# FFN output weights combined and split ahead of time and staged in DRAM; part of the FFN input-weight low halves moved to the vector engine

A Trainium2 kernel in Tile, reviewed for correctness before it was run.

## The reference

~~~python
import jax, jax.numpy as jnp
from jax import lax
import numpy as np
D_MODEL = 1024
BATCH = 1
SEQ = 1024
DEPTH = 1
CHUNK = 64
LEFT_CHUNKS = 8
BAND = (LEFT_CHUNKS + 1) * CHUNK
ATT_HEADS = 8
ATT_HEAD_DIM = 64
ATT_WIDTH = ATT_HEADS * ATT_HEAD_DIM
MAX_REL_DIST = 128
SGU_CHUNK = 128
SGU_GROUPS = 4
SGU_WIDTH = 512
SGU_GROUP_DIM = SGU_WIDTH // SGU_GROUPS
N_BRANCHES = 2
IN_WIDTH = 3 * ATT_WIDTH + 2 * SGU_WIDTH + N_BRANCHES * D_MODEL
D_FF = -(-(8 * D_MODEL) // (3 * 256)) * 256
EPS = 1e-6
kernel_name = "hybrid_chunk_attn_sgu_block"
def rmsnorm(x, g):
    xf = x.astype(jnp.float32)
    xf = xf * lax.rsqrt(jnp.mean(xf * xf, axis=-1, keepdims=True) + EPS)
    return (xf * g.astype(jnp.float32)).astype(x.dtype)
def layernorm(x, g, b):
    xf = x.astype(jnp.float32)
    mu = jnp.mean(xf, axis=-1, keepdims=True)
    var = jnp.mean(jnp.square(xf - mu), axis=-1, keepdims=True)
    y = (xf - mu) * lax.rsqrt(var + EPS) * g.astype(jnp.float32) + b.astype(jnp.float32)
    return y.astype(x.dtype)
def chunked_rel_attention(q, k, v, rel_bias):
    B, S, H, Dh = q.shape
    nc = S // CHUNK
    pad = LEFT_CHUNKS * CHUNK
    qc = q.reshape(B, nc, CHUNK, H, Dh)
    kp = jnp.pad(k, ((0, 0), (pad, 0), (0, 0), (0, 0)))
    vp = jnp.pad(v, ((0, 0), (pad, 0), (0, 0), (0, 0)))
    band_idx = jnp.arange(nc)[:, None] * CHUNK + jnp.arange(BAND)[None, :]
    kb = kp[:, band_idx]
    vb = vp[:, band_idx]
    scores = jnp.einsum('bcqhd,bckhd->bhcqk', qc, kb).astype(jnp.float32) * (Dh ** -0.5)
    q_pos = pad + jnp.arange(CHUNK)
    k_pos = jnp.arange(BAND)
    rel = jnp.clip(q_pos[:, None] - k_pos[None, :], -MAX_REL_DIST, MAX_REL_DIST) + MAX_REL_DIST
    bias = rel_bias.astype(jnp.float32)[:, rel]
    scores = scores + bias[None, :, None, :, :]
    key_chunk = jnp.arange(nc)[:, None] - LEFT_CHUNKS + (k_pos // CHUNK)[None, :]
    valid = key_chunk >= 0
    scores = jnp.where(valid[None, None, :, None, :], scores, jnp.float32(-1e30))
    probs = jax.nn.softmax(scores, axis=-1).astype(v.dtype)
    out = jnp.einsum('bhcqk,bckhd->bcqhd', probs, vb)
    return out.reshape(B, S, H * Dh)
def spatial_gating(u, v, ln_g, ln_b, w_s, b_s):
    B, S, _ = v.shape
    ng = S // SGU_CHUNK
    v = layernorm(v, ln_g, ln_b)
    vg = v.reshape(B, ng, SGU_CHUNK, SGU_GROUPS, SGU_GROUP_DIM)
    causal = jnp.tril(jnp.ones((SGU_CHUNK, SGU_CHUNK), dtype=bool))
    w = jnp.where(causal[None], w_s, jnp.zeros_like(w_s))
    mixed = jnp.einsum('gts,bnsgd->bntgd', w, vg) + b_s.T[None, None, :, :, None]
    return u * mixed.reshape(B, S, SGU_WIDTH)
def setup_inputs(seed: int = 0) -> dict:
    key = jax.random.key(seed)
    ks = jax.random.split(key, 16)
    f32 = jnp.float32
    def nrm(k, shape, scale):
        return jax.random.normal(k, shape, f32) * scale
    x = nrm(ks[0], (BATCH, SEQ, D_MODEL), 1.0)
    norm_mix = 1.0 + nrm(ks[1], (DEPTH, D_MODEL), 0.02)
    w_in = nrm(ks[2], (DEPTH, D_MODEL, IN_WIDTH), D_MODEL ** -0.5)
    att_rel_bias = nrm(ks[3], (DEPTH, ATT_HEADS, 2 * MAX_REL_DIST + 1), 0.1)
    sgu_norm_gain = 1.0 + nrm(ks[4], (DEPTH, SGU_WIDTH), 0.02)
    sgu_norm_bias = nrm(ks[5], (DEPTH, SGU_WIDTH), 0.02)
    sgu_w = nrm(ks[6], (DEPTH, SGU_GROUPS, SGU_CHUNK, SGU_CHUNK), 0.5 * SGU_CHUNK ** -0.5)
    sgu_b = 1.0 + nrm(ks[7], (DEPTH, SGU_GROUPS, SGU_CHUNK), 0.02)
    w_br_att = nrm(ks[8], (DEPTH, ATT_WIDTH, D_MODEL), ATT_WIDTH ** -0.5)
    w_br_sgu = nrm(ks[9], (DEPTH, SGU_WIDTH, D_MODEL), SGU_WIDTH ** -0.5)
    b_gate = nrm(ks[10], (DEPTH, N_BRANCHES, D_MODEL), 0.02)
    w_out = nrm(ks[11], (DEPTH, D_MODEL, D_MODEL), D_MODEL ** -0.5)
    norm_ffn = 1.0 + nrm(ks[12], (DEPTH, D_MODEL), 0.02)
    w_ffn_in = nrm(ks[13], (DEPTH, D_MODEL, 2 * D_FF), D_MODEL ** -0.5)
    w_ffn_out = nrm(ks[14], (DEPTH, D_FF, D_MODEL), D_FF ** -0.5)
    norm_final = 1.0 + nrm(ks[15], (D_MODEL,), 0.02)
    return {"x": x, "norm_mix": norm_mix, "w_in": w_in, "att_rel_bias": att_rel_bias,
            "sgu_norm_gain": sgu_norm_gain, "sgu_norm_bias": sgu_norm_bias,
            "sgu_w": sgu_w, "sgu_b": sgu_b, "w_br_att": w_br_att, "w_br_sgu": w_br_sgu,
            "b_gate": b_gate, "w_out": w_out, "norm_ffn": norm_ffn,
            "w_ffn_in": w_ffn_in, "w_ffn_out": w_ffn_out, "norm_final": norm_final}
def reference(x, norm_mix, w_in, att_rel_bias, sgu_norm_gain, sgu_norm_bias, sgu_w, sgu_b,
              w_br_att, w_br_sgu, b_gate, w_out, norm_ffn, w_ffn_in, w_ffn_out, norm_final):
    B, S, D = x.shape
    h = x
    for l in range(DEPTH):
        xn = rmsnorm(h, norm_mix[l])
        proj = xn @ w_in[l]
        q, k, v, u, vs, gate_logits = jnp.split(
            proj, np.cumsum([ATT_WIDTH, ATT_WIDTH, ATT_WIDTH, SGU_WIDTH, SGU_WIDTH]).tolist(), axis=-1)
        q = q.reshape(B, S, ATT_HEADS, ATT_HEAD_DIM)
        k = k.reshape(B, S, ATT_HEADS, ATT_HEAD_DIM)
        v = v.reshape(B, S, ATT_HEADS, ATT_HEAD_DIM)
        att = chunked_rel_attention(q, k, v, att_rel_bias[l])
        sgu = spatial_gating(jax.nn.gelu(u), jax.nn.gelu(vs), sgu_norm_gain[l], sgu_norm_bias[l],
                             sgu_w[l], sgu_b[l])
        br_att = att @ w_br_att[l]
        br_sgu = sgu @ w_br_sgu[l]
        gates = jax.nn.sigmoid(gate_logits.reshape(B, S, N_BRANCHES, D) + b_gate[l])
        merged = gates[:, :, 0] * br_att + gates[:, :, 1] * br_sgu
        h = h + merged @ w_out[l]
        hn = rmsnorm(h, norm_ffn[l])
        g, up = jnp.split(hn @ w_ffn_in[l], 2, axis=-1)
        h = h + (jax.nn.silu(g) * up) @ w_ffn_out[l]
    return rmsnorm(h, norm_final)
_first_inputs = setup_inputs
def setup_inputs(seed=0):
    import zlib
    import numpy as np
    out = dict(_first_inputs(seed))
    spreads = {}
    factors = {'norm_mix': 5.586,
     'att_rel_bias': 22.663,
     'sgu_norm_gain': 62.274,
     'sgu_norm_bias': 56.36,
     'sgu_b': 23.324,
     'b_gate': 8.0,
     'norm_ffn': 17.117,
     'norm_final': 8.203}
    for name, (base, spread) in spreads.items():
        noise = np.random.default_rng([zlib.crc32(name.encode()), seed]).standard_normal(out[name].shape)
        drawn = base * np.exp(spread * noise) if base else spread * noise
        out[name] = __import__('jax').numpy.asarray(drawn.astype(out[name].dtype))
    for name, factor in factors.items():
        out[name] = (out[name] * factor).astype(out[name].dtype)
    return out
_narrow_inputs = setup_inputs
def setup_inputs(seed=0):
    out = dict(_narrow_inputs(seed))
    wider = {'att_rel_bias': 4.12,
     'sgu_norm_gain': 3.64,
     'sgu_norm_bias': 3.61,
     'sgu_b': 3.26,
     'norm_final': 3.22}
    for name, times in wider.items():
        mean = out[name].mean()
        out[name] = (mean + times * (out[name] - mean)).astype(out[name].dtype)
    return out
_drawn_inputs = setup_inputs
def setup_inputs(seed=0):
    import zlib
    import numpy as np
    out = dict(_drawn_inputs(seed))
    spreads = {}
    factors = {}
    for name, (base, spread) in spreads.items():
        noise = np.random.default_rng([zlib.crc32(name.encode()), seed]).standard_normal(out[name].shape)
        drawn = base * np.exp(spread * noise) if base else spread * noise
        out[name] = __import__('jax').numpy.asarray(drawn.astype(out[name].dtype))
    for name, factor in factors.items():
        out[name] = (out[name] * factor).astype(out[name].dtype)
    return out
~~~

## The kernel before

This version passed the check below.

Parts that the change does not touch are left out, as marked.

~~~python
from contextlib import ExitStack
from itertools import chain
import numpy as np
import concourse.bass as bass
import concourse.tile as tile
from concourse import mybir
from concourse._compat import with_exitstack
from concourse.masks import make_identity
F32 = mybir.dt.float32
F32R = mybir.dt.float32r
AF = mybir.ActivationFunctionType
OP = mybir.AluOpType
P = 128
D = 1024
S = 1024
KB = D // P
HALF = 512
NT = S // P
HEADS = 8
DH = 64
PAIRS = HEADS // 2
BANDT = 5
GROUPS = 4
DFF = 2816
FB = DFF // P
PARTS = 3
LAST = FB - 6 * PARTS
TAKE_F = (0, 2, 1, 2, 0, 2, 3, 2, 2, 4, 2, 1)
TAKE_G = (0, 2, 1, 1, 1, 3, 2, 2, 2, 2, 2, 1, 1, 1, 1, 1, 1, 2, 1, 1, 2, 0, 3)
EARLY = (0, 0, 0, 2, 2, 0, 0)
POOL_LO = (0, 2, 6)
SUMS = (0, 0, 1, 2, 2, 2, 0, 1, 3, 3, 1, 0, 1, 0, 0, 0, 0, 0, 0, 0)
LAZY = (0, 0, 1, 1, 1, 1, 1, 1, 1, 1, 1, 1, 1, 1, 1, 1, 1, 1, 1, 1)
TAKE = (2, 2, 1, 1, 1, 1, 1, 1, 1, 1, 1, 1, 1, 1, 1, 1, 1, 1, 1, 1)
LOW_G = ((0, 1, 1, 1, 0, 1, 0, 1, 1, 1, 0, 1, 0, 1, 1, 1, 0, 1, 0, 1, 1), (1, 0, 0, 0, 0, 1, 1, 0, 1, 0, 0, 1, 0, 0, 1, 0, 1, 1, 0, 0, 1))
SHARES = (((4, 5), (4, 4)), ((4, 3), (4, 4)), ((4, 3), (6, 4)), ((4, 4), (3, 3)))
WAKE = 18
SUM_AT, SPREAD_AT = 12, 8
EPS = 1e-6
NEG = -1e30
GELU_A = 0.044715
GELU_C = 0.7978845608028654
@with_exitstack
def encoder_block(ctx: ExitStack, tc: tile.TileContext, xT, w_in, w_v, w_vs, w_att, w_sgu, w_out,
                  w_ffn_in, w_ffn_out, rel, sgu_wT, sgu_rows, sgu_b, vecs, out):
    nc = tc.nc
    PSUM = bass.MemoryType.PSUM
    const = ctx.enter_context(tc.tile_pool(name="const", bufs=1))
    slots = ctx.enter_context(tc.tile_pool(name="slots", bufs=36))
    wpool = ctx.enter_context(tc.tile_pool(name="wpool", bufs=2))
    tmps = ctx.enter_context(tc.tile_pool(name="tmps", bufs=4))
    small = ctx.enter_context(tc.tile_pool(name="small", bufs=4))
    dram = ctx.enter_context(tc.tile_pool(name="dram", bufs=1, space=bass.MemoryType.DRAM))
    mixer = ctx.enter_context(ExitStack())
    more = mixer.enter_context(tc.tile_pool(name="more", bufs=4))
    ps_d = ctx.enter_context(tc.tile_pool(name="ps_d", bufs=2, space=PSUM))
    banks = ctx.enter_context(ExitStack())
    ps_w = banks.enter_context(tc.tile_pool(name="ps_w", bufs=1, space=PSUM))
    ctx.enter_context(tc.manual_schedule())
    def slot(name, shape=(P, S), dt=F32, pool=slots):
        return pool.tile(list(shape), dt, name=name, tag="slot")
    def tmp(name):
        return tmps.tile([P, HALF], F32, name=name, tag="tmp")
    halves = (slice(0, HALF), slice(HALF, S))
    psum = {"wide": ps_w, "dense": [(ps_d, "dense", 2)], "n": 0}
    def dense_ps(name):
        pools = psum["dense"]
        psum["n"] += 1
        pool, tag, bufs = pools[psum["n"] % len(pools)]
        return pool.tile([P, HALF], F32, name=name, tag=tag, bufs=bufs)
    def wide_ps(name, tag, shape=(P, S)):
        if psum["wide"] is None:
            return dense_ps(name)
        return psum["wide"].tile(list(shape), F32, name=name, tag=tag, bufs=1 + (tag == "v"))
    units = []
    def block(name, src, cols, keep=None, lo_engine=None):
        units.append(dict(name=name, src=src, cols=cols, keep=keep, lo_engine=lo_engine))
        return units[-1]
    state = {"dma": 0, "split": 0, "current": None, "due": None}
    def two_slots(name, pool=slots):
        return [slot(f"{name}_{part}", dt=F32R, pool=pool) for part in ("hi", "lo")]
    def hi_lo_slot(name):
        t = slot(name, (P, 2, HALF), F32R)
        return t[:, 0], t[:, 1]
    def weight_parts(name, pool=wpool):
        return [pool.tile([P, D], F32R, name=f"{name}_{part}", tag=part) for part in ("hi", "lo")]
    def dma_to(n):
        while state["dma"] < min(n, len(units)):
            u = units[state["dma"]]
            u["raw"] = wpool.tile([P, u["cols"]], F32, name=u["name"] + "_raw", tag="raw")
            nc.sync.dma_start(u["raw"], u["src"])
            state["dma"] += 1
    def split_unit(step):
        u = units[state["split"]]
        dma_to(state["split"] + 1)
        u["hi"], u["lo"] = (u["keep"] or weight_parts)(u["name"])
        u["hi"], u["lo"] = u["hi"][:, :u["cols"]], u["lo"][:, :u["cols"]]
        for a in range(0, u["cols"], step):
            hi, lo, raw = (u[part][:, a:min(a + step, u["cols"])] for part in ("hi", "lo", "raw"))
            nc.scalar.copy(hi, raw)
            yield 1
            (u["lo_engine"] or nc.gpsimd).tensor_tensor(out=lo, in0=raw, in1=hi.bitcast(F32), op=OP.subtract)
            yield 1
        state["split"] += 1
        state["current"] = None
    def split_to(n):
        while state["split"] < min(n, len(units)):
            drain(state["current"] or split_unit(D))
    def split_some():
        if state["current"] is None and state["split"] < min(state["due"], len(units)):
            state["current"] = split_unit(HALF)
        if state["current"] is not None:
            next(state["current"], 0)
    def split_soon(n):
        if state["due"] is None:
# ... lines 116 to 118 left out
    def begin(u):
        n = units.index(u)
        split_to(n + 1)
        dma_to(n + 3)
        split_soon(n + 2)
    def split(dst, src, lo_engine=None):
        hi, lo = dst
        nc.scalar.copy(hi, src)
        (lo_engine or nc.gpsimd).tensor_tensor(out=lo, in0=src, in1=hi.bitcast(F32), op=OP.subtract)
    def passes(u, k, rhs):
        hi, lo = rhs
        wh, wl = u["hi"][:, k * P:(k + 1) * P], u["lo"][:, k * P:(k + 1) * P]
        return ((wh, hi), (wh, lo), (wl, hi))
    def half_unit(u, rhs, s, ps):
        kc = len(rhs)
        for k in range(kc):
            for i, (w, x) in enumerate(passes(u, k, rhs[k])):
                nc.tensor.matmul(ps, w, x[:, s], start=k == 0 and i == 0, stop=k == kc - 1 and i == 2)
                yield
    def put_low(low):
        engine, lo, src, hi = low.pop(0)
        engine.tensor_tensor(out=lo, in0=src, in1=hi, op=OP.subtract)
    def multiply(ps, weights, blocks, first):
        wh, wl = weights
        last = len(blocks) - 1
        for k, (hi, lo) in enumerate(blocks):
            ws = slice(k * P, (k + 1) * P)
# ... lines 146 to 155 left out
    def dense(u, rhs, evac):
        begin(u)
        for half in range(2):
# ... lines 159 to 165 left out
            if ops is not None:
                pending.append(ops)
    def take(gen, n):
        for _ in range(n):
            if next(gen, 0) == 0:
                return
    def drain(*gens):
        for g in gens:
            for _ in g:
# ... lines 175 to 191 left out
    vec = const.tile([P, 40], F32, name="vec")
    nc.sync.dma_start(vec, vecs)
    g_mix, g_ffn, g_fin, b_gate = vec[:, 0:8], vec[:, 8:16], vec[:, 16:24], vec[:, 24:40]
    ident = const.tile([P, P], F32, name="ident")
    make_identity(nc, ident)
    ones = const.tile([P, 1], F32, name="ones")
    nc.gpsimd.memset(ones, 1.0)
    minus_half = const.tile([P, NT], F32, name="minus_half")
    nc.gpsimd.memset(minus_half, -0.5)
    def inverse_rms(name, ss, n):
        a = small.tile([P, n], F32, name=name + "_a", tag="rms_a")
        y = small.tile([P, n], F32, name=name + "_y", tag="rms_y")
        t = small.tile([P, n], F32, name=name + "_t", tag="rms_t")
# ... lines 205 to 221 left out
    acc = slot("acc")
    def load_x(k, parts=1):
        x.append(slot(f"x{k}"))
        xg.append((slot(f"xh{k}", dt=F32R), slot(f"xl{k}", dt=F32R)))
# ... lines 226 to 240 left out
    def load_first(c0, c1):
        s = slice(c0 * P, c1 * P)
        for u in (qw[0], kw[0]):
            if c0 == 0:
                for part in ("raw", "hi", "lo"):
                    u[part] = wpool.tile([P, D], F32 if part == "raw" else F32R, name=u["name"] + part, tag=part)
# ... lines 247 to 253 left out
    warm = small.tile([P, 1], F32, name="warm", tag="warm", bufs=1)
    nc.scalar.activation(warm, ones, AF.Square)
    POOL_SQUARES = (2, 3)
# ... lines 257 to 295 left out
    rstd_tok = const.tile([P, NT], F32, name="rstd_tok")
# ... lines 297 to 355 left out
    def load_bias(h):
        b = apool.tile([P, band], F32, name=f"bias{h}", tag="bias", bufs=3)
# ... lines 358 to 366 left out
    def scores(i):
# ... lines 368 to 381 left out
        p = apool.tile([P, band], F32, name=f"p{i}", tag="p")
        low, tot, inv = (small.tile([P, 1], F32, name=f"{n}{i}", tag=n) for n in ("low", "tot", "inv"))
# ... lines 384 to 395 left out
    def turn(i):
# ... lines 397 to 402 left out
        if t % 2 == 0:
            pairs[h] = apool.tile([P, 2, band], F32R, name=f"pth{i}", tag="pth")
        hi = pairs[h][:, t % 2]
        lo = apool.tile([P, band], F32R, name=f"ptl{i}", tag="ptl")
# ... lines 407 to 443 left out
    def put_values(i):
# ... lines 445 to 450 left out
        low = apool.tile([P, 2 * P], F32, name=f"low{i}", tag="low", bufs=1)[:DH]
# ... lines 452 to 497 left out
    with tc.tile_pool(name="apool", bufs=2) as apool:
# ... lines 499 to 542 left out
    late = mixer.enter_context(tc.tile_pool(name="late", bufs=6))
# ... lines 544 to 550 left out
    def gate_values():
# ... lines 552 to 556 left out
        agg = small.tile([P, NT, 2], F32, name="agg", tag="agg", bufs=1)
        scale = small.tile([P, NT], F32, name="lnr", tag="lnr", bufs=1)
        rest = {}
        def gelu_end(t):
            y = vh[t // 2][:, t % 2]
            drain(rest.pop(t)(y))
            stats = small.tile([P, 6], F32, name=f"stats{t}", tag="stats")
            nc.vector.bn_stats(stats, y)
            nc.vector.bn_aggr(agg[:, t], stats)
        def deviations(t0, n):
            a, s = (small.tile([P, n], F32, name=f"ln{x}{t0}", tag=f"ln{x}") for x in "as")
# ... lines 568 to 732 left out
    ps_f = ctx.enter_context(tc.tile_pool(name="ps_f", bufs=6, space=PSUM))
# ... lines 734 to 741 left out
    def load_gate(b, j, half=None):
        if j < KB:
# ... lines 744 to 747 left out
            else:
                t = wpool.tile([P, D], F32, name=f"wg{b}_{j}", tag="raw")
                nc.sync.dma_start(t, src)
                raws_m[b, j, 0], raws_m[b, j, 1] = (t[:, s] for s in halves)
    def prepare_m(n):
        while state_m["next"] < min(n, len(order_m)):
# ... lines 754 to 757 left out
            a11, a12, a21, a22 = (raws_m.get((b, j, half)) for b in range(2) for half in range(2))
            def combine(dst, op, x, y):
                nc.vector.tensor_tensor(out=dst, in0=x, in1=y, op=op)
                return dst
            if p == "6":
                live_m[j]["s3"] = combine(late.tile([P, HALF], F32, name=f"s3_{j}", tag="s3", bufs=1), OP.subtract, a11, a21)
# ... lines 764 to 783 left out
    def collect_m(i):
# ... lines 785 to 800 left out
        if p == "1":
            e["s"] = of_branch(1, j - 1, 0) if j < 3 else late.tile([P, HALF], F32, name=f"p1_{j}", tag="p1", bufs=1)
# ... lines 803 to 855 left out
    def load_w(j):
        pool = wpool if j in (0, 2) else fpool if j in (4, 6) else None
        raws_w[j] = slot(f"wo{j}") if pool is None else pool.tile([P, D], F32, name=f"wo{j}", tag="raw")
        nc.sync.dma_start(raws_w[j], w_out[j])
    def combine_w(r):
        (a11, a12), (a21, a22) = ([raws_w[2 * r + row][:, s] for s in halves] for row in range(2))
        kept_w[r] = slot(f"wo_s{r}", (P, 2, HALF))
        s1, s4 = (kept_w[r][:, n] for n in range(2))
        minus_w[r] = combine(f"wo_s3_{r}", OP.subtract, a11, a21)
        yield 1
        nc.vector.tensor_tensor(out=s1, in0=a21, in1=a22, op=OP.add)
        yield 1
        minus(a11, s1, a11)
        yield 1
        minus(s4, a12, a11)
        yield 1
    def prepare_w(n):
        while state_w["next"] < min(n, len(order_w)):
            i = state_w["next"]
            p, r = order_w[i]
            if i % 2 == 0:
                parts_w[i // 2] = two_slots(f"wo_{i}") if i == 2 else weight_parts(f"wo_{i}", wpool if i // 2 % 4 < 2 else fpool)
            a11, a12 = (raws_w[2 * r][:, s] for s in halves)
            src = {"1": lambda: a11, "2": lambda: a12, "6": lambda: a11, "7": lambda: minus_w[r],
                   "4": lambda: raws_w[2 * r + 1][:, halves[1]], "5": lambda: kept_w[r][:, 0],
                   "3": lambda: kept_w[r][:, 1]}[p]()
            c = slice(i % 2 * HALF, (i % 2 + 1) * HALF)
            split([x[:, c] for x in parts_w[i // 2]], src, nc.vector if i % 2 else None)
            state_w["next"] += 1
    drain(ending)
    ending = other_operands_m()
    right_w, banks_w = {}, {}
    def operands_w():
        low, tiles = [], {}
        def put_w(name, k, src):
            if k % 2 == 0:
                tiles[name] = [slot(f"{name}w{x}{k}", (P, 2, HALF), F32R) for x in "hl"]
            hi, lo = (t[:, k % 2] for t in tiles[name])
            right_w.setdefault(name, []).append((hi, lo))
            nc.scalar.copy(hi, src)
            low.append((nc.gpsimd if k == 2 and name != "t2" else nc.vector, lo, src, hi.bitcast(F32)))
            if len(low) > 1:
                put_low(low)
        def m(half, k):
            return of_branch(0, half, k)
        for k in range(4):
            t2 = late.tile([P, HALF], F32, name=f"t2_{k}", tag="s3", bufs=1) if k == 0 else tmp(f"t2_{k}")
# ... lines 903 to 907 left out
        for name, half, k0 in (("t3", 1, 0), ("t4", 0, 4), ("t1", 0, 0), ("b22", 1, 4)):
            for k in range(4):
                put_w(name, k, m(half, k0 + k))
                yield 1
        put_low(low)
    others_w = operands_w()
    for i, (p, j) in enumerate(order_m):
# ... lines 915 to 920 left out
        if j == KB - 1:
            take(others_w, EARLY["1625734".index(p)])
        product_m(i)
        for g in pending[:]:
            if next(g, 0) == 0:
                pending.remove(g)
        g = collect_m(i)
        if next(g, 0):
            pending.append(g)
        take(ending, (4, 3, 3, 3, 2, 2)[i] if i < 6 else 0)
    while pending:
        for g in pending[:]:
            if next(g, 0) == 0:
                pending.remove(g)
    mixer.close()
    ffn = ctx.enter_context(ExitStack())
    fpool = ffn.enter_context(tc.tile_pool(name="fpool", bufs=2))
    def ftmp(name):
        return fpool.tile([P, HALF], F32, name=name, tag="ftmp", bufs=6)
    h = []
    h_dram = dram.tile([KB, P, S], F32, name="h_dram")
    act_dram = dram.tile([FB, P, S], F32, name="act_dram")
    def add_squares(acc, x, first, engine):
        if first:
            nc.scalar.activation(acc, x, AF.Square)
            return
        q = tmp("sq")[:, :x.shape[1]]
        nc.scalar.activation(q, x, AF.Square)
        engine.tensor_tensor(out=acc, in0=acc, in1=q, op=OP.add)
    def residual(j):
        if j < KB:
            h.append(slot(f"h{j}"))
            nc.sync.dma_start(h[j], xT[j * P:(j + 1) * P, :])
    def operand(name):
        return [[slot(f"{name}{part}{i}", (P, 2, HALF), F32R) for i in range(2)] for part in "hl"]
    def put(name, k, src, lo_engine):
        split([x[k // 2][:, k % 2] for x in right[name]], src, lo_engine)
    right = {}
    exact = [slot(f"exact{i}", (P, 2, HALF)) for i in range(KB // 2)]
    def normed(k, s, bc, dst):
        nc.vector.scalar_tensor_tensor(dst, h[k][:, s], g_ffn[:, k:k + 1], bc, op0=OP.mult, op1=OP.mult)
    AHEAD = 4
    order = [("1", 0)] + [x for f in range(1, AHEAD) for x in (("1", f), ("2", f - 1))] + [("2", AHEAD - 1)]
    for f in range(FB):
        order += [("5", f)] * (f == 0 or f >= AHEAD) + [("6", f), ("3", f), ("7", f)]
        if f + 1 < AHEAD:
            order += [("5", f + 1), ("4", f)]
        elif f + 1 < FB:
            order += [("1", f + 1), ("4", f), ("2", f + 1)]
        else:
            order += [("4", f)]
    raws, sums, parts, state_f = {}, {}, {}, {"next": 0}
    def load_raw(f, i):
        name = f"f{'gu'[i]}{f}"
        pool = (fpool, wpool)[i if f < 2 else 1 - f % 2]
        t = slot(name) if 2 <= f < AHEAD else pool.tile([P, D], F32, name=name, tag="raw")
        nc.sync.dma_start(t, w_ffn_in[i * FB + f])
        raws.setdefault(f, []).append(t)
    def load_pair(f):
        if f < FB:
            load_raw(f, 0)
            load_raw(f, 1)
    def combine(name, op, x, y):
        t = fpool.tile([P, HALF], F32, name=name, tag="sum", bufs=3)
        nc.vector.tensor_tensor(out=t, in0=x, in1=y, op=op)
        return t
    def prepare_to(n):
        while state_f["next"] < min(n, len(order)):
            i = state_f["next"]
            p, f = order[i]
            if i % 2 == 0:
                parts[i // 2] = weight_parts(f"w{i}", (fpool, fpool, wpool, wpool)[i // 2 % 4])
            (g0, g1), (u0, u1) = ((x[:, :HALF], x[:, HALF:]) for x in (raws[f][0], raws[f][-1]))
            if p == "5":
                src = sums["s1"] = combine(f"s1_{f}", OP.add, u0, u1)
            elif p == "6":
                src = sums["s2"] = combine(f"s2_{f}", OP.subtract, sums["s1"], g0)
            elif p == "3":
                src = combine(f"s4_{f}", OP.subtract, g1, sums["s2"])
            elif p == "7":
                src = combine(f"s3_{f}", OP.subtract, g0, u0)
            else:
                src = {"1": g0, "2": g1, "4": u1}[p]
            c = slice(i % 2 * HALF, (i % 2 + 1) * HALF)
            split([x[:, c] for x in parts[i // 2]], src)
            if (p, f) == ("7", 1):
                load_pair(5)
            if p == "4" and (f == 1 or f > 3):
                load_pair(4 if f == 1 else f + 2)
            state_f["next"] += 1
    acc = [ftmp("acc0"), ftmp("acc1")]
    right_w.update(b11=first_half[:4], b21=first_half[4:])
    lazy = []
    def finish_row(j, half, first=False, last=False):
        x = h[j][:, halves[half]]
        if first:
            nc.scalar.activation(acc[half], x, AF.Square)
        else:
            q = tmp("sq")
            nc.scalar.activation(q, x, AF.Square)
            if last:
                do_lazy(99)
            lazy.append(lambda: (nc.vector if last else nc.gpsimd).tensor_tensor(out=acc[half], in0=acc[half], in1=q, op=OP.add))
            if last:
                do_lazy(99)
        if half:
            nc.sync.dma_start(h_dram[j], h[j])
    def do_lazy(n):
        for _ in range(min(n, len(lazy))):
            lazy.pop(0)()
    def add_to(j, half, x, engine=nc.vector):
        dst = h[j][:, halves[half]]
        engine.tensor_tensor(out=dst, in0=dst, in1=x, op=OP.add)
    def collect_w(i):
# ... lines 1035 to 1037 left out
        if p == "1":
            x = ftmp(f"p1w{r}")
            nc.scalar.copy(x, ps)
            for row, half in ((1, 0), (0, 1), (1, 1)):
                lazy.append(lambda j=2 * r + row, half=half: add_to(j, half, x, nc.gpsimd))
        elif p == "2":
            add_to(2 * r, 0, ps)
            finish_row(2 * r, 0, r == 0)
        elif p == "6":
            add_to(2 * r, 1, ps)
        elif p == "7":
            add_to(2 * r + 1, 1, ps)
        elif p == "4":
            add_to(2 * r + 1, 0, ps)
            finish_row(2 * r + 1, 0, last=r == 3)
        elif p == "5":
            add_to(2 * r + 1, 1, ps)
            finish_row(2 * r + 1, 1, r == 0)
# ... lines 1056 to 1064 left out
    def first_operands(k):
# ... lines 1066 to 1068 left out
        normed(k, halves[0], bc, blk)
        put(("b11", "b21")[k // 4], k % 4, blk, nc.gpsimd if k in POOL_LO else nc.vector)
    AHEAD_W = [3] * 14 + [5] * 14
    combining = chain(*(combine_w(r) for r in range(4)))
    STAGE = order_w.index(("5", 0))
    for i, (p, r) in enumerate(order_w):
# ... lines 1075 to 1083 left out
        if n == 3:
            for f in range(AHEAD):
                load_raw(f, 0)
        if n == 6:
# ... lines 1088 to 1095 left out
        if n == 1:
            ps2 = dense_ps("bc2_0")
            spread(cols, ps2, 4)
            bc = ftmp("bc")
            nc.scalar.copy(bc, ps2)
        collect_w(i)
        take(combining, SUMS[i] if i < 20 else 0)
        do_lazy(LAZY[i] if i < 20 else 1)
        take(others_w, TAKE[i] if i < 20 else 9)
        for k in ((), (0,), (1,), (2,), (3,), (4,), (5,), (6, 7))[n] if n >= 0 else ():
            first_operands(k)
    live = {}
    def product(i):
        p, f = order[i]
        e = live.setdefault(f, {})
        name, first = bank_of[p]
        if first:
            e[name] = dense_ps(f"{name}_{f}")
        multiply(e[name], [x[:, i % 2 * HALF:(i % 2 + 1) * HALF] for x in parts[i // 2]],
                 [[x[k // 2][:, k % 2] for x in right[moving[p]]] for k in range(4)], first)
        if i % 2:
            del parts[i // 2]
    def store_act(f, half, x):
        nc.sync.dma_start(act_dram[f][:, halves[half]], x)
    def collect(i):
        p, f = order[i]
        e = live[f]
        if p == "1":
            if f < 2:
                e["sg"] = [ftmp(f"p1_{f}"), ftmp(f"g0_{f}")]
            else:
                t = slot(f"sg{f}", (P, 2, HALF))
                e["sg"] = [t[:, 0], t[:, 1]]
            nc.scalar.copy(e["sg"][0], e["c1"])
        elif p == "2":
            nc.scalar.activation(e["sg"][1], e["c1"], AF.Silu)
        elif p == "5":
            e["p15"] = ftmp(f"p15_{f}")
            nc.scalar.copy(e["p15"], e["c3"])
            nc.gpsimd.tensor_tensor(out=e["p15"], in0=e["p15"], in1=e["sg"][0], op=OP.add)
        elif p == "6":
            e["g"] = tmp(f"g{f}")
            nc.vector.tensor_tensor(out=e["g"], in0=e["c2"], in1=e["sg"][0], op=OP.add)
        elif p == "3":
            nc.vector.tensor_tensor(out=e["g"], in0=e["c3"], in1=e["g"], op=OP.add)
            nc.scalar.activation(e["g"], e["g"], AF.Silu)
        elif p == "7":
            u = tmp(f"u1_{f}")
            nc.vector.tensor_tensor(out=u, in0=e["c2"], in1=e["p15"], op=OP.add)
            nc.vector.tensor_tensor(out=u, in0=u, in1=e["g"], op=OP.mult)
            store_act(f, 1, u)
        else:
            u = tmp(f"u0_{f}")
            nc.vector.tensor_tensor(out=u, in0=e["c2"], in1=e["sg"][0], op=OP.add)
            nc.vector.tensor_tensor(out=u, in0=u, in1=e["sg"][1], op=OP.mult)
            store_act(f, 0, u)
            del live[f]
# ... lines 1153 to 1157 left out
    def other_operands(bc):
        low = []
        def put_later(name, k, src):
            hi, lo = (x[k // 2][:, k % 2] for x in right[name])
            nc.scalar.copy(hi, src)
            low.append((nc.vector if k % 2 else nc.gpsimd, lo, src, hi.bitcast(F32)))
            if len(low) > 1:
                put_low(low)
        fill(b12, "b12")
        fill(t12, "t12")
        right["t1"] = operand("t1")
        for k in range(4):
            normed(k, halves[1], bc, at(b12, k))
            nc.vector.tensor_tensor(out=at(t12, k), in0=at(b12, k), in1=at(exact, k), op=OP.subtract)
            put_later("t1", k, at(t12, k))
            yield 1
        fill(b22, "b22f")
        right["t2"] = operand("t2")
        for k in range(4):
            normed(4 + k, halves[1], bc, at(b22, k))
            nc.vector.tensor_tensor(out=at(t12, k), in0=at(b22, k), in1=at(t12, k), op=OP.subtract)
            put_later("t2", k, at(t12, k))
            yield 1
        right["b22"] = operand("b22")
        for k in range(4):
            put_later("b22", k, at(b22, k))
            yield 1
        for name, tiles, x, y in (("t3", b12, b22, b12), ("t4", exact[2:], exact[2:], t12)):
            right[name] = operand(name)
            for k in range(4):
                nc.vector.tensor_tensor(out=at(tiles, k), in0=at(x, k), in1=at(y, k), op=OP.subtract)
                put_later(name, k, at(tiles, k))
                yield 1
        put_low(low)
    others = iter(())
    last_pair = order.index(("4", FB - 2))
    for i in range(last_pair - 5):
        prepare_to(i + 4)
        product(i)
        collect(i)
        if i == 0:
            load_raw(2, 1)
            load_raw(3, 1)
            cols = inverse_rms("rms2_1", sum_features("ss2_1", acc[1], 4), 4)
        if i == 1:
            bc = dense_ps("bc2_1")
            spread(cols, bc, 4)
            others = other_operands(bc)
        take(others, TAKE_F[i] if i < len(TAKE_F) else 2)
    order_g = [(0, r, p) for p, r in (("1", 0), ("1", 1), ("1", 2), ("2", 0), ("1", 3), ("2", 1), ("2", 2), ("2", 3))]
    order_g += [(c, r, p) for c in range(PARTS) for r in range(4) for p in ("1652734" if c else "65734")]
    fo = [block(f"fo{j}", w_ffn_out[j][:, PARTS * 6 * P:], LAST * P, keep=hi_lo_slot,
                lo_engine=nc.vector if j == 1 else None) for j in range(KB)]
    staged, right_g, act = {}, {}, {}
    W3 = 3 * P
    def stage_act(f):
        staged[f] = slot(f"stage{f}")
        nc.sync.dma_start(staged[f], act_dram[f])
    def operands_g(c):
        low = []
        one, two = ([staged.pop(6 * c + 3 * i + k) for k in range(3)] for i in range(2))
        x = {n: [t[:, halves[h]] for t in ts] for n, ts, h in
             (("b11", one, 0), ("b12", one, 1), ("b21", two, 0), ("b22", two, 1))}
        x.update(t1=x["b11"], t2=x["b11"], t3=x["b12"], t4=x["b21"])
        sums = dict(t1=("b12", "b11"), t2=("b22", "t1"), t3=("b22", "b12"), t4=("b21", "t2"))
        n = 0
        for name in ("b11", "t1", "t2", "b21", "t3", "b22", "t4") if c else ("b11", "b21", "t1", "t2", "t3", "b22", "t4"):
            right_g[c, name] = []
            for k in range(3):
                src = x[name][k]
                if name in sums:
                    y, z = (x[m][k] for m in sums[name])
                    nc.vector.tensor_tensor(out=src, in0=y, in1=z, op=OP.subtract)
                hi, lo = hi_lo_slot(f"{name}_{c}_{k}")
                right_g[c, name].append((hi, lo))
                nc.scalar.copy(hi, src)
                low.append((nc.vector if LOW_G[min(c, 1)][n] else nc.gpsimd, lo, src, hi.bitcast(F32)))
                n += 1
                if len(low) > 1:
                    put_low(low)
                yield 1
        put_low(low)
    rows_g, parts_g, sums_g, state_g = {}, {}, {}, {"next": 0}
    def load_rows(n):
        c, r = n // 4, n % 4
        if c < PARTS:
            rows_g[c, r] = []
            for j in (2 * r, 2 * r + 1):
                t = slot(f"fo{c}_{j}") if r % 2 or n == 2 else wpool.tile([P, D], F32, name=f"fo{c}_{j}", tag="raw")
                nc.sync.dma_start(t[:, :2 * W3], w_ffn_out[j][:, c * 2 * W3:(c + 1) * 2 * W3])
                rows_g[c, r].append(t)
    def prepare_g(n):
        while state_g["next"] < min(n, len(order_g)):
            i = state_g["next"]
            c, r, p = order_g[i]
            s_g = sums_g.setdefault(r, {})
            (a11, a12), (a21, a22) = ((t[:, :W3], t[:, W3:2 * W3]) for t in rows_g[c, r])
            def combine(name, op, x, y):
                t = tmp(f"{name}_{i}")[:, :W3]
                nc.vector.tensor_tensor(out=t, in0=x, in1=y, op=op)
                return t
            if p == "6":
                s_g["s1"] = combine("s1", OP.add, a21, a22)
                src = s_g["s2"] = combine("s2", OP.subtract, s_g["s1"], a11)
            elif p == "3":
                src = combine("s4", OP.subtract, a12, s_g["s2"])
            elif p == "7":
                src = combine("s3", OP.subtract, a11, a21)
            else:
                src = {"1": a11, "2": a12, "4": a22, "5": s_g.get("s1")}[p]
            t = wpool.tile([P, D], F32R, name=f"g{i}", tag=("hi", "lo")[i % 2])
            parts_g[i] = t[:, :W3], t[:, HALF:HALF + W3]
            split(parts_g[i], src)
            if p == "4":
                load_rows(4 * c + r + 2 if c else {0: 4, 3: 5}.get(r, 4 * PARTS))
            state_g["next"] += 1
    banks_g = {}
    def product_g(i):
        c, r, p = order_g[i]
        name, first = bank_of[p]
        if first:
            banks_g[name, r] = dense_ps(f"{name}_{c}_{r}")
        multiply(banks_g[name, r], parts_g.pop(i), right_g[c, moving[p]], first)
    def collect_g(i):
        c, r, p = order_g[i]
        if p == "1" and c == 0:
            nc.scalar.copy(first_g[:, r], banks_g["c1", r])
            return
        name, row, half = {"1": ("c1", None, None), "2": ("c1", 0, 0), "5": ("c3", 1, 1), "3": ("c3", 0, 1),
                           "6": ("c2", 0, 1), "7": ("c2", 1, 1), "4": ("c2", 1, 0)}[p]
        dst = first_g[:, r] if p == "1" else h[2 * r + row][:, halves[half]]
        nc.vector.tensor_tensor(out=dst, in0=dst, in1=banks_g[name, r], op=OP.add)
        if p == "4" and c == PARTS - 1:
            for row, half in ((0, 1), (1, 1), (1, 0)):
                dst = h[2 * r + row][:, halves[half]]
                nc.gpsimd.tensor_tensor(out=dst, in0=dst, in1=first_g[:, r], op=OP.add)
    def split_act(f):
        act[f] = two_slots(f"act{f}")
        split(act[f], staged.pop(f), nc.vector)
    coming = iter(())
    for i in range(last_pair - 5, len(order)):
        f = i - last_pair + 5
        if f < 6:
            stage_act(f)
        if order[i] == ("5", FB - 1):
            coming = operands_g(0)
            load_rows(0)
            load_rows(1)
            load_rows(2)
        prepare_to(i + 5)
        product(i)
        collect(i)
        take(coming, 2 if order[i] in (("5", FB - 1), ("6", FB - 1), ("3", FB - 1)) else 1)
        if order[i] == ("6", FB - 1):
            prepare_g(1)
            load_rows(3)
        if order[i] == ("7", FB - 1):
            prepare_g(3)
            product_g(0)
    prepare_g(4)
    ffn.close()
    gpool = ctx.enter_context(tc.tile_pool(name="gpool", bufs=1))
    h_all = gpool.tile([P, KB, S], F32, name="h_all", tag="h")
    h = [h_all[:, j] for j in range(KB)]
    first_g = gpool.tile([P, 4, HALF], F32, name="first_g", tag="first")
    for j in range(0, KB, 2):
        nc.sync.dma_start(h_all[:, j:j + 2], h_dram[j:j + 2].rearrange("k p t -> p k t"))
    later = [i for i in range(8) if order_g[i][2] == "2"]
    for i, (c, r, p) in enumerate(order_g):
        n = i - 28 * c
        prepare_g(i + 4)
        if i:
            product_g(i)
        if i not in later:
            collect_g(i)
        if n == i and 12 <= i < 16:
            collect_g(later[i - 12])
        f = n - (5 if c else 8)
        if 0 <= f < 6 and 6 * (c + 1) + f < FB:
            stage_act(6 * (c + 1) + f)
        if c + 1 < PARTS:
            if n == (12 if c else 14):
                coming = operands_g(c + 1)
        elif n in (12, 15, 18, 21):
            split_act(6 * PARTS + (n - 12) // 3)
        take(coming, TAKE_G[i] if i < len(TAKE_G) else 1)
        if i == len(order_g) - 4:
            split_to(units.index(fo[0]) + 1)
    act = [act[f] for f in range(6 * PARTS, FB)]
    acc = slot("acc3")
    begin(fo[0])
    token_parts = ((0, 512), (512, 768), (768, 1024))
    squares = {}
    def finish(i):
# ... lines 1352 to 1362 left out
        spread(cols, ps, n)
        rstd = tmp(f"rstd3_{i}")[:, :b - a]
        nc.scalar.copy(rstd, ps)
        yield 1
        for j in range(KB):
            pool = j % 3 == 2
            (nc.gpsimd if pool else nc.vector).tensor_tensor(
                out=h[j][:, s], in0=h[j][:, s], in1=rstd if pool else ps, op=OP.mult)
            if j in (0, 2, 5, 7):
                j0 = {0: 0, 2: 1, 5: 3, 7: 6}[j]
                rows = out[j0 * P:(j + 1) * P, s]
                nc.sync.dma_start(rows.rearrange("(k p) t -> p k t", p=P), h_all[:, j0:j + 1, s])
            yield 1
    end = iter(())
    for i, (a, b) in enumerate(token_parts):
        s = slice(a, b)
        for j in range(KB):
            ps = dense_ps(f"last{i}_{j}")[:, :b - a]
            drain(half_unit(fo[j], act, s, ps))
            if i == 0 and j + 1 < KB:
                begin(fo[j + 1])
            nc.vector.tensor_tensor(out=h[j][:, s], in0=h[j][:, s], in1=ps, op=OP.add)
            if 1 < j:
                nc.vector.tensor_tensor(out=acc[:, s], in0=acc[:, s], in1=squares[i], op=OP.add)
            squares[i] = tmp(f"sq3_{i}_{j}")[:, :b - a] if j else acc[:, s]
            nc.scalar.activation(squares[i], h[j][:, s], AF.Square)
            nc.scalar.activation(h[j][:, s], h[j][:, s], AF.Copy, scale=g_fin[:, j:j + 1])
            if i:
                take(end, {2: 1, 4: 2, 5: 2, 6: 1}.get(j, 0))
        drain(end)
        end = finish(i)
    drain(end)
def _blocks(w):
    k, n = w.shape[0] // P, w.shape[1] // P
# ... lines 1397 to 1399 left out
def kernel(**inputs):
# ... lines 1401 to 1405 left out
    arrays = {
# ... lines 1407 to 1413 left out
        "w_ffn_in": _blocks(a["w_ffn_in"][0]),
        "w_ffn_out": _blocks(a["w_ffn_out"][0]),
        "rel": a["att_rel_bias"][0][:, far],
        "sgu_wT": a["sgu_w"][0].transpose(2, 0, 1),
# ... lines 1418 to 1424 left out
    aps = {n[3:]: nc.dram_tensor(n, v.shape, mybir.dt.from_np(v.dtype), kind="ExternalInput").ap()
           for n, v in arrays.items()}
    out = nc.dram_tensor("out", (D, S), F32, kind="ExternalOutput").ap()
# ... lines 1428 to 1432 left out
~~~

## The change

The FFN-out phase used to load, combine and split its Strassen weights while its own matmuls ran. Now a generator, `weights_g`, does this during the FFN-in phase from trip `MAKE_FROM`, writes each ready high/low pair to `g_dram`, and leaves `prepare_g` with a single load per product into six rotating `wpool` buffers. To relieve GpSimd, the low halves of FFN-in products "1", "2", "4" and "7" go to the vector engine, issued one item late so that vector does not wait on the scalar copy. The product "5" evacuation becomes a single vector add out of PSUM.

~~~diff
--- before.py
+++ after.py
@@ -28,8 +28,10 @@
 TAKE_F = (0, 2, 1, 2, 0, 2, 3, 2, 2, 4, 2, 1)
 TAKE_G = (0, 2, 1, 1, 1, 3, 2, 2, 2, 2, 2, 1, 1, 1, 1, 1, 1, 2, 1, 1, 2, 0, 3)
 EARLY = (0, 0, 0, 2, 2, 0, 0)
 POOL_LO = (0, 2, 6)
+VECTOR_LO = "1247"
+MAKE_FROM = 15
 SUMS = (0, 0, 1, 2, 2, 2, 0, 1, 3, 3, 1, 0, 1, 0, 0, 0, 0, 0, 0, 0)
 LAZY = (0, 0, 1, 1, 1, 1, 1, 1, 1, 1, 1, 1, 1, 1, 1, 1, 1, 1, 1, 1)
 TAKE = (2, 2, 1, 1, 1, 1, 1, 1, 1, 1, 1, 1, 1, 1, 1, 1, 1, 1, 1, 1)
 LOW_G = ((0, 1, 1, 1, 0, 1, 0, 1, 1, 1, 0, 1, 0, 1, 1, 1, 0, 1, 0, 1, 1), (1, 0, 0, 0, 0, 1, 1, 0, 1, 0, 0, 1, 0, 0, 1, 0, 1, 1, 0, 0, 1))
@@ -968,9 +970,9 @@
         elif f + 1 < FB:
             order += [("1", f + 1), ("4", f), ("2", f + 1)]
         else:
             order += [("4", f)]
-    raws, sums, parts, state_f = {}, {}, {}, {"next": 0}
+    raws, sums, parts, state_f, low_f = {}, {}, {}, {"next": 0}, []
     def load_raw(f, i):
         name = f"f{'gu'[i]}{f}"
         pool = (fpool, wpool)[i if f < 2 else 1 - f % 2]
         t = slot(name) if 2 <= f < AHEAD else pool.tile([P, D], F32, name=name, tag="raw")
@@ -1001,9 +1003,16 @@
                 src = combine(f"s3_{f}", OP.subtract, g0, u0)
             else:
                 src = {"1": g0, "2": g1, "4": u1}[p]
             c = slice(i % 2 * HALF, (i % 2 + 1) * HALF)
-            split([x[:, c] for x in parts[i // 2]], src)
+            hi, lo = (x[:, c] for x in parts[i // 2])
+            nc.scalar.copy(hi, src)
+            while low_f:
+                put_low(low_f)
+            if f >= AHEAD and p in VECTOR_LO:
+                low_f.append((nc.vector, lo, src, hi.bitcast(F32)))
+            else:
+                nc.gpsimd.tensor_tensor(out=lo, in0=src, in1=hi.bitcast(F32), op=OP.subtract)
             if (p, f) == ("7", 1):
                 load_pair(5)
             if p == "4" and (f == 1 or f > 3):
                 load_pair(4 if f == 1 else f + 2)
@@ -1130,10 +1139,9 @@
         elif p == "2":
             nc.scalar.activation(e["sg"][1], e["c1"], AF.Silu)
         elif p == "5":
             e["p15"] = ftmp(f"p15_{f}")
-            nc.scalar.copy(e["p15"], e["c3"])
-            nc.gpsimd.tensor_tensor(out=e["p15"], in0=e["p15"], in1=e["sg"][0], op=OP.add)
+            nc.vector.tensor_tensor(out=e["p15"], in0=e["c3"], in1=e["sg"][0], op=OP.add)
         elif p == "6":
             e["g"] = tmp(f"g{f}")
             nc.vector.tensor_tensor(out=e["g"], in0=e["c2"], in1=e["sg"][0], op=OP.add)
         elif p == "3":
@@ -1188,9 +1196,50 @@
                 nc.vector.tensor_tensor(out=at(tiles, k), in0=at(x, k), in1=at(y, k), op=OP.subtract)
                 put_later(name, k, at(tiles, k))
                 yield 1
         put_low(low)
+    order_g = [(0, r, p) for p, r in (("1", 0), ("1", 1), ("1", 2), ("2", 0), ("1", 3), ("2", 1), ("2", 2), ("2", 3))]
+    order_g += [(c, r, p) for c in range(PARTS) for r in range(4) for p in ("1652734" if c else "65734")]
+    W3 = 3 * P
+    g_dram = dram.tile([len(order_g), P, 2 * W3], F32, name="g_dram")
+    def weights_g():
+        late_lo = []
+        def finish_lo():
+            for n, t, src in late_lo:
+                nc.vector.tensor_tensor(out=t[:, W3:2 * W3], in0=src, in1=t[:, :W3].bitcast(F32), op=OP.subtract)
+                nc.sync.dma_start(g_dram[n], t[:, :2 * W3].bitcast(F32))
+            late_lo.clear()
+        for c in range(PARTS):
+            for r in range(4):
+                rows = [slot(f"fo{c}_{j}") for j in (2 * r, 2 * r + 1)]
+                for t, j in zip(rows, (2 * r, 2 * r + 1)):
+                    nc.sync.dma_start(t[:, :2 * W3], w_ffn_out[j][:, c * 2 * W3:(c + 1) * 2 * W3])
+                yield 1
+                yield 1
+                finish_lo()
+                yield 1
+                (a11, a12), (a21, a22) = ((t[:, :W3], t[:, W3:2 * W3]) for t in rows)
+                kept = slot(f"gs{c}_{r}", (P, 2, HALF))
+                s1, s3 = (kept[:, n, :W3] for n in range(2))
+                for p in "1725634":
+                    if p == "7":
+                        nc.vector.tensor_tensor(out=s3, in0=a11, in1=a21, op=OP.subtract)
+                    elif p == "5":
+                        nc.vector.tensor_tensor(out=s1, in0=a21, in1=a22, op=OP.add)
+                    elif p == "6":
+                        nc.vector.tensor_tensor(out=a11, in0=s1, in1=a11, op=OP.subtract)
+                    elif p == "3":
+                        nc.vector.tensor_tensor(out=a12, in0=a12, in1=a11, op=OP.subtract)
+                    src = {"1": a11, "2": a12, "4": a22, "5": s1, "6": a11, "7": s3, "3": a12}[p]
+                    n = order_g.index((c, r, p))
+                    t = slot(f"g{n}", dt=F32R)
+                    nc.scalar.copy(t[:, :W3], src)
+                    finish_lo()
+                    late_lo.append((n, t, src))
+                    yield 1
+        finish_lo()
     others = iter(())
+    making = weights_g()
     last_pair = order.index(("4", FB - 2))
     for i in range(last_pair - 5):
         prepare_to(i + 4)
         product(i)
@@ -1203,14 +1252,14 @@
             bc = dense_ps("bc2_1")
             spread(cols, bc, 4)
             others = other_operands(bc)
         take(others, TAKE_F[i] if i < len(TAKE_F) else 2)
-    order_g = [(0, r, p) for p, r in (("1", 0), ("1", 1), ("1", 2), ("2", 0), ("1", 3), ("2", 1), ("2", 2), ("2", 3))]
-    order_g += [(c, r, p) for c in range(PARTS) for r in range(4) for p in ("1652734" if c else "65734")]
+        if i >= MAKE_FROM:
+            take(making, 1)
+    drain(making)
     fo = [block(f"fo{j}", w_ffn_out[j][:, PARTS * 6 * P:], LAST * P, keep=hi_lo_slot,
                 lo_engine=nc.vector if j == 1 else None) for j in range(KB)]
     staged, right_g, act = {}, {}, {}
-    W3 = 3 * P
     def stage_act(f):
         staged[f] = slot(f"stage{f}")
         nc.sync.dma_start(staged[f], act_dram[f])
     def operands_g(c):
@@ -1236,41 +1285,15 @@
                 if len(low) > 1:
                     put_low(low)
                 yield 1
         put_low(low)
-    rows_g, parts_g, sums_g, state_g = {}, {}, {}, {"next": 0}
-    def load_rows(n):
-        c, r = n // 4, n % 4
-        if c < PARTS:
-            rows_g[c, r] = []
-            for j in (2 * r, 2 * r + 1):
-                t = slot(f"fo{c}_{j}") if r % 2 or n == 2 else wpool.tile([P, D], F32, name=f"fo{c}_{j}", tag="raw")
-                nc.sync.dma_start(t[:, :2 * W3], w_ffn_out[j][:, c * 2 * W3:(c + 1) * 2 * W3])
-                rows_g[c, r].append(t)
+    parts_g, state_g = {}, {"next": 0}
     def prepare_g(n):
         while state_g["next"] < min(n, len(order_g)):
             i = state_g["next"]
-            c, r, p = order_g[i]
-            s_g = sums_g.setdefault(r, {})
-            (a11, a12), (a21, a22) = ((t[:, :W3], t[:, W3:2 * W3]) for t in rows_g[c, r])
-            def combine(name, op, x, y):
-                t = tmp(f"{name}_{i}")[:, :W3]
-                nc.vector.tensor_tensor(out=t, in0=x, in1=y, op=op)
-                return t
-            if p == "6":
-                s_g["s1"] = combine("s1", OP.add, a21, a22)
-                src = s_g["s2"] = combine("s2", OP.subtract, s_g["s1"], a11)
-            elif p == "3":
-                src = combine("s4", OP.subtract, a12, s_g["s2"])
-            elif p == "7":
-                src = combine("s3", OP.subtract, a11, a21)
-            else:
-                src = {"1": a11, "2": a12, "4": a22, "5": s_g.get("s1")}[p]
-            t = wpool.tile([P, D], F32R, name=f"g{i}", tag=("hi", "lo")[i % 2])
-            parts_g[i] = t[:, :W3], t[:, HALF:HALF + W3]
-            split(parts_g[i], src)
-            if p == "4":
-                load_rows(4 * c + r + 2 if c else {0: 4, 3: 5}.get(r, 4 * PARTS))
+            t = wpool.tile([P, D], F32R, name=f"g{i}", tag=("raw", "hi", "lo")[i % 3])
+            nc.sync.dma_start(t[:, :2 * W3].bitcast(F32), g_dram[i])
+            parts_g[i] = t[:, :W3], t[:, W3:2 * W3]
             state_g["next"] += 1
     banks_g = {}
     def product_g(i):
         c, r, p = order_g[i]
@@ -1300,18 +1323,14 @@
         if f < 6:
             stage_act(f)
         if order[i] == ("5", FB - 1):
             coming = operands_g(0)
-            load_rows(0)
-            load_rows(1)
-            load_rows(2)
         prepare_to(i + 5)
         product(i)
         collect(i)
         take(coming, 2 if order[i] in (("5", FB - 1), ("6", FB - 1), ("3", FB - 1)) else 1)
         if order[i] == ("6", FB - 1):
             prepare_g(1)
-            load_rows(3)
         if order[i] == ("7", FB - 1):
             prepare_g(3)
             product_g(0)
     prepare_g(4)
@@ -1324,9 +1343,9 @@
         nc.sync.dma_start(h_all[:, j:j + 2], h_dram[j:j + 2].rearrange("k p t -> p k t"))
     later = [i for i in range(8) if order_g[i][2] == "2"]
     for i, (c, r, p) in enumerate(order_g):
         n = i - 28 * c
-        prepare_g(i + 4)
+        prepare_g(i + 6)
         if i:
             product_g(i)
         if i not in later:
             collect_g(i)
~~~

## The check

The check is the build for the chip, then a run in the instruction-level simulator with its race detector on. The run must end, and the outputs must be finite and agree with the reference within bounds. The ways it can end:

A. it passes
B. a data race: two accesses to the same memory (SBUF, PSUM or DRAM) that nothing orders, a PSUM bank conflict among them
C. a semaphore race: a wait that different increments can meet, or an increment or clear that is not ordered with a wait and can change what the wait sees
D. deadlock or hang: instructions wait on each other for ever, whether the build finds the cycle, the simulator stops, or the run times out
E. NaN or inf turns up in an output or on the way
F. wrong values: finite, but they differ from the reference by more than the check allows
G. a read of memory that was never written or still holds another tile's data, or an access out of bounds
H. the build refuses the kernel: no space, an operand or instruction that the hardware rules do not allow, or a check of the builder such as low-precision accumulation
I. the chip stops the program with an error

## The review, before the run

**Deferred low halves in `prepare_to` (least trust).** Item i writes its high half at once. With `f >= AHEAD and p in VECTOR_LO` its low half is only queued, by `low_f.append(...)`. The sole consumer is `while low_f: put_low(low_f)`, which runs after the scalar copy of the next prepared item.

- In mid-stream this is sound. `prepare_to(i + 4)` has prepared item i+3, so everything through i+2 is flushed before `product(i)`.
- `order` has 22 × 7 = 154 items and ends with `order += [("4", f)]`, so item 153 is ("4", 21). 21 >= 4 and "4" is in "1247", so its low half is queued.
- At i = 149, `prepare_to(154)` prepares item 153. Every later call finds `state_f["next"] == len(order)`, so the loop body never runs again.
- Neither the second FFN loop, `prepare_g` nor the code after the loop touches `low_f`. By contrast, `weights_g` ends with `finish_lo()` and `operands_g` with `put_low(low)`.
- Item 153 is odd, so it owns columns 512–1023 of `parts[76]`, taken from `fpool` since 76 % 4 = 0. Item 152's low half is flushed while 153 is prepared, so the low tile has a slot and its first half is valid.
- The second half is never written. `product(153)` multiplies by that low part in the third pass over each of four k blocks. The slot came from an earlier `lo` tile of `fpool` (`parts[72]` or `parts[73]`), so the bytes belong to an earlier tile.

**Slots.** At i = 15 there are live 28 operand tiles, `fg2 fu2 fg3 fu3`, `sg2` and `sg3`, 34 in all; two row tiles make 36.

- At i = 18 `fg2` is free and `g0` takes its place.
- At i = 19 the first write of `gs0_0` needs a 37th slot and the next g tile a 38th. `fu2` is released only by item 23, prepared at i = 20.
- With strict program order on every engine this is a slot deadlock at build: the scalar copy of `s3` would sit ahead of the copy that releases `fu2`.
- If ready work may pass a blocked write, item 23's copy and GpSimd subtract free `fu2`, and `g0` frees itself through its low half and store.
- Steady state is about 35, which fits.
- 120 yields against 127 trips (15..141), then `drain(making)`: the generator finishes before the staging loop.

**`load_pair(f + 2)` after "4".** It reuses the raw slot of `fu{f}`, whose last reader is now the deferred vector subtract. The DMA waits for it. The next item's copy does not depend on that DMA, so there is no cycle.

**In-place Winograd sums.** In "1725634", `s3` reads `a11` before "6" overwrites it. The low half of "1" is flushed at "7" and that of "2" at "5", before `a11` and `a12` change. "3" computes a12 − s2. These are correct.

**`g_dram`.** Each of the 84 rows is written once and read after `drain(making)`. It is a tracked pool tile, so the load waits for the store. The Trainium skill's "DMA: Bandwidth & Descriptors" page says queue order alone would not suffice, but completion waits do. Sizes agree: 2·W3 = 768 columns.

**Six-buffer rotation in `prepare_g`.** Trip i loads tile i+5 into the slot of tile i−1, whose product was issued on the previous trip. `fo0_raw` can take the slot of `g78`. Safe.

**F32R loads.** The load uses `.bitcast(F32)` on the SBUF side and `g_dram` is F32, so there is no casting DMA. Values were rounded by the scalar copy or vector write before the store. A builder rule that an F32R matmul operand must come from an F32R writer could object; a small risk.

**"5" evacuation.** One PSUM input (`c3`) and one SBUF input on vector is legal. It gives the same sum as before.

**Numerics.** Nothing else changes the arithmetic.

The slot shortage depends on how strictly order is kept. The missing final flush does not: if the kernel builds, `product(153)` reads bytes no instruction wrote for that tile.

A 3%, B 2%, C 1%, D 28%, E 4%, F 3%, G 48%, H 10%, I 1%

Forecast: G

## The result

The version deadlocked.

~~~text
DeadlockException: Deadlock detected!
Tile gs0_0_6767 (needed by I-6791, InstTensorTensor from kernel.py::1225) is waiting for a slot of tag 'slot' of pool 'slots' (bufs=36); all of that tag's slots are held by b11h0_6117, b11h1_6118, b11l0_6119, b11l1_6120, b21h0_6221, b21h1_6222, b21l0_6223, b21l1_6224, b22h0_6474, b22h1_6475, b22l0_6476, b22l1_6477, fg3_6169, fo0_0_6702, fo0_1_6703, fu2_6300, fu3_6302, g0_6768, sg2_6393, sg3_6443, t1h0_6346, t1h1_6347, t1l0_6348, t1l1_6349, t2h0_6401, t2h1_6402, t2l0_6403, t2l1_6404, t3h0_6524, t3h1_6525, t3l0_6526, t3l1_6527, t4h0_6561, t4h1_6562, t4l0_6563, t4l1_6564.
If the tiles on a line above must be live at the same time, raise bufs= for their tag or give some of them another tag.
  line 1447, in kernel: with tile.TileContext(nc) as tc:
~~~

## The repair

A later version passed the same check. Against the failing version:

~~~diff
--- before.py
+++ after.py
@@ -24,19 +24,19 @@
 DFF = 2816
 FB = DFF // P
 PARTS = 3
 LAST = FB - 6 * PARTS
 TAKE_F = (0, 2, 1, 2, 0, 2, 3, 2, 2, 4, 2, 1)
 TAKE_G = (0, 2, 1, 1, 1, 3, 2, 2, 2, 2, 2, 1, 1, 1, 1, 1, 1, 2, 1, 1, 2, 0, 3)
 EARLY = (0, 0, 0, 2, 2, 0, 0)
 POOL_LO = (0, 2, 6)
 VECTOR_LO = "1247"
-MAKE_FROM = 15
+MAKE_FROM = 18
 SUMS = (0, 0, 1, 2, 2, 2, 0, 1, 3, 3, 1, 0, 1, 0, 0, 0, 0, 0, 0, 0)
 LAZY = (0, 0, 1, 1, 1, 1, 1, 1, 1, 1, 1, 1, 1, 1, 1, 1, 1, 1, 1, 1)
 TAKE = (2, 2, 1, 1, 1, 1, 1, 1, 1, 1, 1, 1, 1, 1, 1, 1, 1, 1, 1, 1)
 LOW_G = ((0, 1, 1, 1, 0, 1, 0, 1, 1, 1, 0, 1, 0, 1, 1, 1, 0, 1, 0, 1, 1), (1, 0, 0, 0, 0, 1, 1, 0, 1, 0, 0, 1, 0, 0, 1, 0, 1, 1, 0, 0, 1))
 SHARES = (((4, 5), (4, 4)), ((4, 3), (4, 4)), ((4, 3), (6, 4)), ((4, 4), (3, 3)))
 WAKE = 18
 SUM_AT, SPREAD_AT = 12, 8
 EPS = 1e-6
 NEG = -1e30
@@ -1002,19 +1002,19 @@
             elif p == "7":
                 src = combine(f"s3_{f}", OP.subtract, g0, u0)
             else:
                 src = {"1": g0, "2": g1, "4": u1}[p]
             c = slice(i % 2 * HALF, (i % 2 + 1) * HALF)
             hi, lo = (x[:, c] for x in parts[i // 2])
             nc.scalar.copy(hi, src)
             while low_f:
                 put_low(low_f)
-            if f >= AHEAD and p in VECTOR_LO:
+            if f >= AHEAD and p in VECTOR_LO and i < len(order) - 1:
                 low_f.append((nc.vector, lo, src, hi.bitcast(F32)))
             else:
                 nc.gpsimd.tensor_tensor(out=lo, in0=src, in1=hi.bitcast(F32), op=OP.subtract)
             if (p, f) == ("7", 1):
                 load_pair(5)
             if p == "4" and (f == 1 or f > 3):
                 load_pair(4 if f == 1 else f + 2)
             state_f["next"] += 1
     acc = [ftmp("acc0"), ftmp("acc1")]
@@ -1209,20 +1209,18 @@
                 nc.sync.dma_start(g_dram[n], t[:, :2 * W3].bitcast(F32))
             late_lo.clear()
         for c in range(PARTS):
             for r in range(4):
                 rows = [slot(f"fo{c}_{j}") for j in (2 * r, 2 * r + 1)]
                 for t, j in zip(rows, (2 * r, 2 * r + 1)):
                     nc.sync.dma_start(t[:, :2 * W3], w_ffn_out[j][:, c * 2 * W3:(c + 1) * 2 * W3])
                 yield 1
                 yield 1
-                finish_lo()
-                yield 1
                 (a11, a12), (a21, a22) = ((t[:, :W3], t[:, W3:2 * W3]) for t in rows)
                 kept = slot(f"gs{c}_{r}", (P, 2, HALF))
                 s1, s3 = (kept[:, n, :W3] for n in range(2))
                 for p in "1725634":
                     if p == "7":
                         nc.vector.tensor_tensor(out=s3, in0=a11, in1=a21, op=OP.subtract)
                     elif p == "5":
                         nc.vector.tensor_tensor(out=s1, in0=a21, in1=a22, op=OP.add)
                     elif p == "6":
@@ -1230,19 +1228,20 @@
                     elif p == "3":
                         nc.vector.tensor_tensor(out=a12, in0=a12, in1=a11, op=OP.subtract)
                     src = {"1": a11, "2": a12, "4": a22, "5": s1, "6": a11, "7": s3, "3": a12}[p]
                     n = order_g.index((c, r, p))
                     t = slot(f"g{n}", dt=F32R)
                     nc.scalar.copy(t[:, :W3], src)
                     finish_lo()
                     late_lo.append((n, t, src))
                     yield 1
-        finish_lo()
+                finish_lo()
+                yield 1
     others = iter(())
     making = weights_g()
     last_pair = order.index(("4", FB - 2))
     for i in range(last_pair - 5):
         prepare_to(i + 4)
         product(i)
         collect(i)
         if i == 0:
             load_raw(2, 1)
~~~

## Which parts matter

Each of these was run through the same check:

- the repair without its part at lines 1218 to 1219 (from `finish_lo()`) of the failing version: passed the check
- the repair without its part at lines 1239 to 1239 (from `finish_lo()`) of the failing version: passed the check
- only the part of the repair at lines 33 to 33 (from `MAKE_FROM = 15`) of the failing version: read memory that it had not written, or went out of bounds ("RuntimeError: Attempt to read data for sbuf tensor w152_lo_9744 (id: 1507) accessed memory that's potentially conflicting with /   - w144_lo_9594 (line 88, id: 1483)")
- the repair without its part at lines 1011 to 1011 (from `if f >= AHEAD and p in VECTOR_LO:`) of the failing version: read memory that it had not written, or went out of bounds ("RuntimeError: Attempt to read data for sbuf tensor w152_lo_9744 (id: 1507) accessed memory that's potentially conflicting with /   - w144_lo_9594 (line 88, id: 1483)")
- only the part of the repair at lines 1011 to 1011 (from `if f >= AHEAD and p in VECTOR_LO:`) of the failing version: deadlocked, as before
- only the part of the repair at lines 1218 to 1219 (from `finish_lo()`) of the failing version: deadlocked, as before

## Why

**The fault.** `MAKE_FROM = 15` starts `weights_g` while pool `slots` (36 buffers) is nearly full. The generator's first write to `gs0_0` needs a 37th slot. Every slot that could free up is released only by work that the code writes after that write.

**Which instruction waits.** The tool puts I-6791 at line 1225. Counting down from `finish_lo()` at line 1218 gives `nc.vector.tensor_tensor(out=s3, in0=a11, in1=a21, op=OP.subtract)`. `kept = slot(f"gs{c}_{r}", (P, 2, HALF))` takes its slot at that write.

**Trips.** The loop gives `making` one step per trip.

- At 15 the row loads into `fo0_0` and `fo0_1` are issued.
- Trips 16 and 17 only pass yields, with an empty `finish_lo()`.
- At 18 `g0` is written for product "1".
- At 19 product "7" comes, and with it the `s3` write.

**Slots at trip 19.** 28 operand tiles (`b11`, `b21`, `b22`, `t1` to `t4`, four each), `fu2`, `fg3`, `fu3`, `sg2`, `sg3`, `fo0_0`, `fo0_1` and `g0` make 36. That is exactly the tool's list. `fg2` is absent because item 21, ("7", 2), prepared at trip 18, was its last reader.

**Code order of waiter and holders.** The waiter is on vector at trip 19. Two holders come free soonest, and both are released later in the code.

- `g0` was written at trip 18. Its release needs the low half and the store in `finish_lo()`. Within trip 19 that call comes after `s3`, and the low half is also a vector instruction.
- `fu2` was loaded long before. Its last reader is item 23, ("4", 2), prepared at trip 20. The scalar copy there comes after trip 19's `nc.scalar.copy(t[:, :W3], src)`, whose source is `s3`.

So `s3` waits for a slot, `g0` waits for vector to pass `s3`, and `fu2` waits for scalar to pass the copy of `s3`. `fo0_0` and `fo0_1` are read by still later steps of the generator. The other holders are read at later trips.

**The repair.** `MAKE_FROM = 18` removes the deadlock. Alone, it built and reached the simulator. With it, `fu2` is gone (trip 20) before `s3` is written (trip 22 with the old yields, 21 in the full repair). The count before `s3` is then 35, and `gs0_0` takes the 36th slot. Product "7"'s own g tile still has to wait, but vector can now finish `g0`'s low half, and the store frees `g0`. This is a cure by the same count: the wait that remains is met by work on other engines, though there is no slot to spare.

**A second fault.** The change at line 1011 has nothing to do with the deadlock; alone, it still deadlocked. It cures a fault that the deadlock hid. Item 153's low half is queued in `low_f` and never flushed, so the second half of `w152_lo` is never written. The two runs with `MAKE_FROM = 18` but without that part stop on that tile, against `w144_lo`.

**Not needed.** This holds for each part of the moved `finish_lo()` (lines 1218 and 1239): lines 1218 to 1219 alone still deadlocked, and the repair passes with either one of the two parts left out.

**Not settled.** Lines 33 and 1011 together, without both `finish_lo()` parts, were not run. By the same count, with the yields of the failing version, `MAKE_FROM = 16` would already free `fu2` in time; not run. That vector and scalar keep code order here is inferred from `tc.manual_schedule()` and the result; no run isolates it.

## On a chip

No program comes out of the build, so nothing reaches a chip; had the same waits been emitted, vector and scalar would stop for good, which the Trainium skill's "Debugging Trainium Hangs" lists as an unsatisfiable set of dependencies. The hidden second fault would do harm: by the code, `product(153)` would multiply by whatever an earlier tile left in the second half of `w152_lo`, giving wrong values.

## The review in hindsight

The review found both faults, then ranked them the wrong way round. It counted 36 slots at trip 15, the 37th at trip 19 and `fu2` released at trip 20, and wrote "With strict program order on every engine this is a slot deadlock at build". It gave D 28%.

The condition was rightly stated; what went wrong is the weight given to the escape it left open: "If ready work may pass a blocked write, item 23's copy and GpSimd subtract free `fu2`, and `g0` frees itself through its low half and store." That needs `g0`'s low half to be able to overtake `s3` on the same vector engine, or item 23's copy to overtake the copy of `s3` on scalar.

The kernel's head has `ctx.enter_context(tc.manual_schedule())`, which the review never weighed. It speaks for code order per engine. The order of the lines inside the "7" step, `s3`, then the copy, then `finish_lo()`, then shows that `g0` cannot free itself.

Order of discovery also counted. A slot deadlock is found at build, before any read is simulated, so with both faults present D comes first.

The analysis of the missing final flush was exact. The two runs that got past the build without the line 1011 part stop on `w152_lo`, in the buffer of `w144_lo`, which is `parts[72]`, one of the two the review named.

## What to carry to other kernels

When a generator that takes slots is woven into a loop with a nearly full pool, count the live tiles at each first write. For the write that exceeds `bufs`, check that some holder's last reader comes earlier in the code, or on an engine not queued behind the waiter, directly or through a wait on another engine. Moving the start by a few trips can decide it.

When work is deferred by one item, check that the last item is flushed. A build-time deadlock can hide such a fault until it is cured.
